# A change to a kernel

A Trainium2 kernel in raw Bass for eight cores. Each change is traced through the code before it is run; then its result is given, and at the end why.

## The inputs

From the reference program:

~~~python
D_MODEL = 2048
BATCH = 8
SEQ = 2048
DEPTH = 1
HEAD_DIM = 128
N_HEADS_A = 8
N_HEADS_B = 8
D_A = N_HEADS_A * HEAD_DIM
D_B = N_HEADS_B * HEAD_DIM
D_MIX = D_A + D_B
IDX_HEADS = 16
IDX_DIM = 64
DSA_TOPK_MAX = 256
MOBA_BLOCK = 256
MOBA_TOPK_MAX = 3
DSA_Q_CHUNK = 64
MOBA_Q_CHUNK = 16
RMS_EPS = 1e-6
NEG_INF = -1e30
COL_WIDTHS = [D_A, D_A, D_A, D_A,
              IDX_HEADS * IDX_DIM, IDX_DIM, IDX_HEADS,
              D_B, D_B, D_B, D_B]
D_IN = sum(COL_WIDTHS)
COL_SPLITS = [int(s) for s in np.cumsum(COL_WIDTHS)[:-1]]
def setup_inputs(seed: int = 0) -> dict:
    key = jax.random.key(seed)
    ks = jax.random.split(key, 12)
    nrm = jax.random.normal
    x = nrm(ks[0], (BATCH, SEQ, D_MODEL), jnp.float32)
    c = nrm(ks[1], (BATCH, D_MODEL), jnp.float32)
    w_ada = nrm(ks[2], (DEPTH, D_MODEL, 3 * D_MODEL), jnp.float32) * (0.5 * D_MODEL ** -0.5)
    b_ada = 0.01 * nrm(ks[3], (DEPTH, 3 * D_MODEL), jnp.float32)
    g_norm = 1.0 + 0.02 * nrm(ks[4], (DEPTH, D_MODEL), jnp.float32)
    w_in = nrm(ks[5], (DEPTH, D_MODEL, D_IN), jnp.float32) * D_MODEL ** -0.5
    q_norm_a = 1.0 + 0.02 * nrm(ks[6], (DEPTH, HEAD_DIM), jnp.float32)
    k_norm_a = 1.0 + 0.02 * nrm(ks[7], (DEPTH, HEAD_DIM), jnp.float32)
    k_norm_idx = 1.0 + 0.02 * nrm(ks[8], (DEPTH, IDX_DIM), jnp.float32)
    q_norm_b = 1.0 + 0.02 * nrm(ks[9], (DEPTH, HEAD_DIM), jnp.float32)
    k_norm_b = 1.0 + 0.02 * nrm(ks[10], (DEPTH, HEAD_DIM), jnp.float32)
    w_out = nrm(ks[11], (DEPTH, D_MIX, D_MODEL), jnp.float32) * D_MIX ** -0.5
    return {"x": x, "c": c, "w_ada": w_ada, "b_ada": b_ada, "g_norm": g_norm, "w_in": w_in,
            "q_norm_a": q_norm_a, "k_norm_a": k_norm_a, "k_norm_idx": k_norm_idx,
            "q_norm_b": q_norm_b, "k_norm_b": k_norm_b, "w_out": w_out}
~~~

## The kernel

This version passes the check below. Parts that the changes do not touch are left out, as marked.

~~~python
import numpy as np
import ml_dtypes
import concourse.bass as bass
import concourse.mybir as mybir
from contextlib import ExitStack
from concourse.bass_utils import run_bass_kernel_spmd
F32 = mybir.dt.float32
BF16 = mybir.dt.bfloat16
U8 = mybir.dt.uint8
AF = mybir.ActivationFunctionType
ALU = mybir.AluOpType
AX = mybir.AxisListType
L = 2048
D = 2048
NB = 16
DIN = 9296
NIT = 14
TOPK = 256
MASKV = -60000.0
EPS = 1e-6
NEG = -1.0e30
QB = ((0, 1024, 2048, 3072), (5200, 6224, 7248, 8272))
UNITS = (8, 9, 10, 11, 12, 13, 14, 15, 0, 1, 2, 3, 4, 5, 6, 7)
GROUPS = ("q0", "q1", "q2", "q3", "k0", "k1", "k2", "k3", "z0", "z1", "v0", "v1", "z2", "z3", "v2", "v3")
LAST_K = (3, 11, 23, 39)
SPAN = (128, 128, 256, 512, 512, 512, 512, 512)
class Sem:
    def __init__(self, name, step=1):
        self.name = name
        self.step = step
        self.handle = None
        self.count = 0
        self.value = {}
    def up(self, *event):
        self.count += self.step
        self.value[event] = self.count
        return self.handle, self.step
    def at(self, *event):
        return self.handle, self.value.get(event, 1)
class Dry:
    def _op(self, *args, **kwargs):
        return self
    then_inc = wait_ge = matmul = transpose = activation = dma_start = memset = max = _op
    tensor_copy = tensor_tensor = tensor_scalar = scalar_tensor_tensor = tensor_reduce = reciprocal = affine_select = _op
def chunks(n, w=512):
    return [(c0, min(w, n - c0)) for c0 in range(0, n, w)]
def mtoff(i):
    return 2048 * i - 64 * i * (i - 1)
def tiles():
    return [(j, i, (max(4 * j, i) - 4 * j) * 128) for j in range(4) for i in range(4 * j + 4)]
TILES = tiles()
def merged(*parts):
    total = [max(sum(c for c, _ in part), 1e-9) for part in parts]
    done = [0.0] * len(parts)
    at = [0] * len(parts)
    while any(at[i] < len(parts[i]) for i in range(len(parts))):
        i = min((i for i in range(len(parts)) if at[i] < len(parts[i])), key=lambda i: (done[i] + parts[i][at[i]][0] / 2) / total[i])
        cost, step = parts[i][at[i]]
        done[i] += cost
        at[i] += 1
        if step is not None:
            yield cost, step
# ... lines 63 to 77 left out
def index_scores(p):
    for tb in (p, 15 - p):
        for ch, (c0, cw) in enumerate(chunks(128 * (tb + 1))):
            cost = 0.06 + cw / 2400.0
            yield cost, ("L", tb, ch, 0)
            yield cost, ("L", tb, ch, 1)
            for h in range(16):
                if h < 14:
                    yield cost, ("L", tb, ch, h + 2)
                yield cost, ("A", tb, ch, h)
        if p < 7:
            yield 0.0, ("DG", p + 1 if tb == p else 14 - p)
def attention(p):
    ahead = 1 if p < 9 else 2
    yield 3.0, None
    for k in range(ahead):
        yield 0.25, ("S", k)
    yield 3.0, None
    for k, (j, i, c0) in enumerate(TILES):
        w = (512 - c0) / 512.0
        if k + ahead < 40:
            yield 0.22 * w + 0.1, ("S", k + ahead)
        yield 0.44 * w, ("PV", k)
        if k == LAST_K[j]:
            yield 1.0, None
            yield 0.0, ("D", j)
            yield 1.5, None
            yield 0.0, ("Y", j)
            if j < 3:
                yield 3.0, None
def bisection(p):
    yield 3.0, None
    yield 3.0, ("R",)
    for k in range(NIT):
        yield 3.6, ("B", k)
    for tb in (p - 1, 16 - p):
        yield 2.0, ("K", tb)
    yield 2.0, None
    for tb in (p - 1, 16 - p):
        for g in range((tb + 8) // 8):
            yield 2.5, ("MT", tb, g)
def gate_columns(p):
    for kh in range(16):
        yield 3.0, ("GA", p - 9, kh)
    yield 3.0, ("GM", p - 9)
def steps(p):
    fill = []
    if p < 16:
        fill = list(projections(p))
    if p < 8:
        fill = list(merged(fill, list(index_scores(p))))
    parts = [fill]
    if p >= 1:
        parts.append(list(attention(p)))
    if 1 <= p <= 8:
        parts.append(list(bisection(p)))
    if 9 <= p <= 12:
        parts.append(list(gate_columns(p)))
    return [step for _, step in merged(*[part for part in parts if part])] + ([("BM", 0), ("BM", 1)] if p < 8 else [])
ORDER = [steps(p) for p in range(17)]
RING = {}
for _p in range(17):
    for _s in ORDER[_p]:
        if _s[0] in ("S", "L", "N", "GT", "BM", "MT", "GM"):
            RING[(_p,) + _s] = len(RING)
LOGIT = {}
CHUNK = {}
for _p in range(8):
    for _s in ORDER[_p]:
        if _s[0] == "L":
            LOGIT[_s[1:]] = len(LOGIT)
        if _s[0] == "A" and _s[3] == 0:
            CHUNK[_s[1:3]] = len(CHUNK)
CHUNKS = list(CHUNK)
BANK = {}
PREV = {}
_user = {}
for _p in range(16):
    for _m in range(16):
        _b = 4 + _m % 2 if _p < 8 else (4, 5, 3)[(16 * (_p - 8) + _m) % 3]
        BANK[_p, _m] = _b
        PREV[_p, _m] = _user.get(_b)
        _user[_b] = (_p, _m)
def build_nc():
    nc = bass.Bass("TRN2", target_bir_lowering=False)
    def dram(n, s, dt=F32, kind="ExternalInput"):
        return nc.dram_tensor(n, s, dt, kind=kind).ap()
# ... lines 165 to 187 left out
    def sb(n, s, dt):
        return es.enter_context(nc.sbuf_tensor(n, s, dt))
    with es:
        hT_t = sb("hT", [128, 16 * 2048], BF16)
        RP_t = [sb("RP%d" % i, [128, 8192], BF16) for i in range(2)]
        W_t = sb("W", [128, 8192], BF16)
        stg_t = [sb("stg%d" % i, [128, 8 * 128], F32) for i in range(2)]
        mask_t = sb("mask", [128, 8704], BF16)
        bmT_t = sb("bmT", [128, 2048], BF16)
        RI = sb("RI", [128, 20480], BF16)
        M = sb("M", [128, 5760], BF16)
        P_t = sb("P", [128, 2048], BF16)
        sqt_t = sb("sqt", [128, 1024], BF16)
        sd = sb("sd", [128, 512], F32)[:, :]
        sd2 = sb("sd2", [128, 512], F32)[:, :]
        cbf = sb("cbf_s", [128, 512], BF16)
        pow2 = sb("pow2_s", [128, 32], F32)
        onesf = sb("onesf", [128, 128], F32)
        ksb = sb("ksb", [128, 8], BF16)[:, :]
        small = sb("small", [128, 432], F32)
        PS = [es.enter_context(nc.psum_tensor("ps%d" % i, [128, 512], F32))[:, :] for i in range(8)]
        acc, o_ps, den_ps = PS[3], PS[6], PS[7]
        hT = hT_t[:, :].rearrange("p (a t) -> p a t", a=16)
        qT, kT, szT = ([t[:, 2048 * r:2048 * (r + 1)] for t in RP_t] for r in range(3))
        vflat = [t[:, 6144:8192] for t in RP_t]
        Vv = [v.rearrange("p (a d) -> p a d", a=16) for v in vflat]
        W = [W_t[:, 2048 * r:2048 * (r + 1)].rearrange("p (a n) -> p a n", a=16) for r in range(4)]
        wwi = W[1][:, :, 0:16]
        stg = [t[:, :].rearrange("p (a n) -> p a n", a=8) for t in stg_t]
        accs = [RI[:, 4352 * i:4352 * (i + 1)].bitcast(F32) for i in range(2)]
        kiT = RI[:, 8704:10752]
        kiT_hi = RI[:, 10752:12800]
        qi = [RI[:, 12800 + 1024 * i:12800 + 1024 * (i + 1)].rearrange("p (a t) -> p a t", a=8) for i in range(2)]
        dgs = [RI[:, 14848 + 2048 * i:14848 + 2048 * (i + 1)].rearrange("p (h n) -> p h n", h=16) for i in range(2)]
        wtok = RI[:, 18944:19456].bitcast(F32).rearrange("p (a h) -> p a h", a=16)
        gtf = RI[:, 19456:19712].bitcast(F32)
        gt = gtf.rearrange("p (a n) -> p a n", a=16)
        m8 = RI[:, 19712:19968].bitcast(F32).rearrange("p (a n) -> p a n", a=16)
        past = RI[:, 19968:20224].bitcast(F32).rearrange("p (a n) -> p a n", a=16)
        mbt = RI[:, 20224:20352]
# ... lines 228 to 247 left out
        Pt = [P_t[:, i * 512:(i + 1) * 512] for i in range(4)]
# ... lines 249 to 251 left out
        ones_bf = cbf[:, 128:256]
# ... lines 253 to 278 left out
        t_ring = Sem("t_ring")
        t_acc = Sem("t_acc")
        t_pv = Sem("t_pv")
# ... lines 282 to 286 left out
        a_ring = Sem("a_ring")
        a_rs = Sem("a_rs")
        a_score = Sem("a_score")
        a_den = Sem("a_den")
        v_mod = Sem("v_mod")
        v_ada = Sem("v_ada")
        v_x = Sem("v_x")
        v_norm = Sem("v_norm")
        v_proj = Sem("v_proj")
        v_dg = Sem("v_dg")
        v_top = Sem("v_top")
        v_mask = Sem("v_mask")
        v_gate = Sem("v_gate")
        v_pm = Sem("v_pm")
        v_y = Sem("v_y")
        v_out = Sem("v_out")
        p_const = Sem("p_const")
        p_cast = Sem("p_cast")
        p_top = Sem("p_top")
        p_wo = Sem("p_wo")
        sems = [d_const, d_c, *d_ada, *d_x, *d_w, *d_qs, *d_qi, *d_ys, d_yr, *d_gada, d_gb, *d_xo, *d_out,
                t_mod, t_x, t_proj, t_ring, t_acc, t_pv, t_out, a_mod, a_x, a_proj, a_sq, a_ring, a_rs, a_score, a_den,
                v_mod, v_ada, v_x, v_norm, v_proj, v_dg, v_top, v_mask, v_gate, v_pm, v_y, v_out, p_const, p_cast, p_top, p_wo]
        def slab(n):
            if n < 8:
                return 4096 + 128 * n, 128, [(W[n % 4], 0, 128)], (("qi", n - 4, 3) if n >= 4 else None)
            if n == 8:
                return 5120, 80, [(W[0][:, :, 0:64], 0, 64), (W[0][:, :, 64:128], 0, 64), (wwi, 64, 80)], ("qi", 5, 3)
            p, i = divmod(n - 9, 4)
            r = (0, 1, 3, 2)[i]
            last = (p - 1, (3, 7, 13, 15)[i]) if p else (("ki", 3), ("wi", 15), ("qi", 7, 3), ("qi", 6, 3))[i]
            u = UNITS[p]
            return QB[u // 8][r] + 128 * (u % 8), 128, [(W[r], 0, 128)], last
        def block_of(tb):
            slot = 0 if tb < 8 else 1
            pair = tb if tb < 8 else 15 - tb
            c0 = 0 if tb < 8 else 128 * (pair + 1)
            return accs[pair % 2][:, c0:c0 + 128 * (tb + 1)], slot, c0
        def released(p, m):
            if PREV[p, m] is None:
                if BANK[p, m] == 3:
                    return a_score.at(*CHUNKS[-1])
                return v_norm.at("ki", 2 + m)
            pp, pm = PREV[p, m]
            g, i = GROUPS[pm][0], int(GROUPS[pm][1])
            if g == "z":
                return a_proj.at("z", pp, i)
            if g == "v":
                return v_proj.at("v", pp, i)
            return v_norm.at(pp, i + (4 if g == "k" else 0))
        def sp(e):
            def load(n):
                c0, ncol, casts, last = slab(n)
                for hf in range(2):
                    if n:
                        e.wait_ge(*p_cast.at(n - 1, hf))
                    e.dma_start(out=stg[hf][:, :, 0:ncol], in_=win_v[:, 8 * hf:8 * hf + 8, c0:c0 + ncol]).then_inc(*d_w[hf].up(n))
            def load_x(tb):
                e.dma_start(out=xs[tb % 8], in_=x_d[tb * 128:(tb + 1) * 128, :]).then_inc(*d_x[tb % 8].up(tb))
            def load_qi(tb):
                slot = 0 if tb < 8 else 1
                e.dma_start(out=qi[slot], in_=qi_v[:, :, tb * 128:(tb + 1) * 128]).then_inc(*d_qi[slot].up(tb))
            e.dma_start(out=c2, in_=c2_d).then_inc(*d_c.up())
            for n in range(32):
                q, r = divmod(n, 8)
                if n >= 8:
                    e.wait_ge(*v_ada.at(n - 8, 1))
                e.dma_start(out=adaw[n % 8], in_=wada_v[:, 2 * r:2 * r + 2, 1024 * q:1024 * (q + 1)]).then_inc(*d_ada[n % 8].up(n))
                if n == 4:
                    for dst, src in ((identf, identf_d), (cbf[:, :], cbf_d), (pow2[:, :], pow2_d), (biasc, biasc_d), (bsh, bsh_d),
                                     (bsc, bsc_d), (g2, g2_d), (gains, gains_d)):
                        e.dma_start(out=dst, in_=src).then_inc(*d_const.up("all"))
                if n in (12, 14, 16, 18):
                    load_x((n - 12) // 2)
# ... lines 361 to 379 left out
            def load_gate(n):
                q, kh = divmod(n, 16)
                if n >= 2:
                    e.wait_ge(*v_ada.at("gate", *divmod(n - 2, 16)))
                e.dma_start(out=gadaw[n % 2], in_=wada_d[kh * 128:(kh + 1) * 128, 4096 + 512 * q:4608 + 512 * q]).then_inc(*d_gada[n % 2].up(n))
# ... lines 385 to 419 left out
            def load_wo(cc):
                for hf in range(2):
                    e.wait_ge(*(p_wo.at(cc - 1, hf) if cc else p_cast.at(72, hf)))
                    e.dma_start(out=stg[hf], in_=wout_v[:, 8 * hf:8 * hf + 8, cc * 128:(cc + 1) * 128]).then_inc(*d_w[hf].up("wo", cc))
            for cc in range(4):
                load_wo(cc)
            for nt in range(64):
                dc, tb = divmod(nt, 16)
                sl = nt % 4
                if nt >= 4:
                    e.wait_ge(*v_out.at(nt - 4))
                else:
                    e.wait_ge(*d_ys[sl].at(7))
# ... lines 433 to 437 left out
        def pool(e):
            e.memset(onesf[:, :], 1.0).then_inc(*p_const.up("ones"))
            e.memset(epsc, EPS).then_inc(*p_const.up("eps"))
            def cast(n):
                c0, ncol, casts, last = slab(n)
                if last is not None:
                    e.wait_ge(*t_proj.at(*last))
                for hf in range(2):
                    e.wait_ge(*d_w[hf].at(n))
                    for dst, s0, s1 in casts:
                        e.tensor_copy(out=dst[:, 8 * hf:8 * hf + 8, :], in_=stg[hf][:, :, s0:s1]).then_inc(*p_cast.up(n, hf))
            for n in range(4):
                cast(n)
            e.wait_ge(*a_x.at("ss", 15))
            e.memset(bmT, 0.0).then_inc(*p_const.up("bmT"))
            e.wait_ge(*t_x.at(3, 15))
            e.wait_ge(*p_const.at("bmT"))
            e.memset(kiT_hi[0:64, :], 0.0).then_inc(*p_const.up("ki_hi"))
            e.wait_ge(*p_const.at("ki_hi"))
            e.memset(kiT[64:128, :], 0.0).then_inc(*p_const.up("ki"))
            e.wait_ge(*p_const.at("ki"))
            e.memset(past, NEG).then_inc(*p_const.up("neg"))
            e.wait_ge(*p_const.at("neg"))
            for n in range(1, 8):
                e.memset(past[:, 2 * n:2 * n + 2, 0:n], 0.0).then_inc(*p_const.up("past"))
            for n in range(4, 13):
                cast(n)
            for p in range(17):
                for s in ORDER[p]:
                    if s[0] == "W":
                        if p < 15:
                            cast(13 + 4 * p + s[1])
                    elif s[0] == "R":
                        for tb in (p - 1, 16 - p):
                            a, slot, c0 = block_of(tb)
                            e.wait_ge(*a_score.at(tb, tb // 4))
                            if tb >= 2:
                                e.wait_ge(*v_top.at("range", tb))
                            e.affine_select(out=a[:, tb * 128:(tb + 1) * 128], in_=a[:, tb * 128:(tb + 1) * 128], pattern=[[-1, 128]],
                                            compare_op=ALU.is_ge, fill=NEG, base=0, channel_multiplier=1).then_inc(*p_top.up(tb))
            e.wait_ge(*t_proj.at(15, 15))
            e.wait_ge(*a_ring.at(RING[12, "GM", 3]))
            for cc in range(16):
                for hf in range(2):
                    e.wait_ge(*d_w[hf].at("wo", cc))
                    e.tensor_tensor(out=wob[:, 8 * hf:8 * hf + 8, cc * 128:(cc + 1) * 128], in0=stg[hf],
                                    in1=gatebc[:, cc * 128:(cc + 1) * 128].unsqueeze(1).to_broadcast([128, 8, 128]),
                                    op=ALU.mult).then_inc(*p_wo.up(cc, hf))
        def act(e):
            e.wait_ge(*d_c.at())
            e.activation(out=sc, in_=c2, func=AF.Silu).then_inc(*a_mod.up("silu"))
            def sum_sq(tb):
                e.wait_ge(*d_x[tb % 8].at(tb))
                if tb:
                    e.wait_ge(*a_x.at("std", tb - 1))
                e.activation(out=xjunk, in_=xs[tb % 8], func=AF.Square, accum_out=ss[:, tb:tb + 1]).then_inc(*a_x.up("ss", tb))
                e.wait_ge(*a_x.at("ss", tb))
                e.activation(out=std[:, tb:tb + 1], in_=ss[:, tb:tb + 1], func=AF.Sqrt, bias=EPS, scale=1.0 / D).then_inc(*a_x.up("std", tb))
            nq = [0]
            def spill_qi(n):
                p, tc = qi_order[n]
                e.wait_ge(*a_proj.at("qi", p, tc))
                e.dma_start(out=qi_d[p, :, tc * 512:(tc + 1) * 512], in_=Pt[n % 4]).then_inc(*d_qs[n % 4].up(n))
            def take_qi(p, tc):
                n = nq[0]
                nq[0] += 1
                e.wait_ge(*t_proj.at("qi", p, tc))
                if n >= 4:
                    e.wait_ge(*d_qs[n % 4].at(n - 4))
                e.activation(out=Pt[n % 4], in_=PS[4 + n % 2], func=AF.Identity).then_inc(*a_proj.up("qi", p, tc))
                if n:
                    spill_qi(n - 1)
            for tb in range(4):
                sum_sq(tb)
            for dh in range(0, 16, 2):
                e.wait_ge(*t_x.at(0, dh))
                e.activation(out=xT0[:, :, dh * 128:(dh + 1) * 128], in_=PS[dh % 4].rearrange("p (t n) -> p t n", t=4),
                             func=AF.Identity).then_inc(*a_x.up("T", dh))
            e.wait_ge(*v_mod.at("A"))
            for G in range(4):
                for dh in range(0, 16, 2):
# ... lines 519 to 531 left out
            def rsqrt(src, ndim, before, done):
                if before is not None:
                    e.wait_ge(*v_norm.at(*before))
                e.activation(out=sd, in_=src, func=AF.Ln, bias=epsc, scale=1.0 / ndim).then_inc(*done)
            e.wait_ge(*p_const.at("eps"))
            for tc in range(4):
                e.wait_ge(*t_proj.at("ki", tc))
                if tc:
                    e.wait_ge(*t_mod.at("kin", tc - 1))
                e.activation(out=sqs[0], in_=PS[4 + tc % 2], func=AF.Square).then_inc(*a_sq.up("ki", tc))
                e.wait_ge(*t_mod.at("kin", tc))
                rsqrt(PS[6 + tc % 2], 64.0, ("ki", tc - 1) if tc else None, a_rs.up("ln", "ki", tc))
                e.wait_ge(*a_rs.at("ln", "ki", tc))
                e.activation(out=sd, in_=sd, func=AF.Exp, scale=-0.5).then_inc(*a_rs.up("ki", tc))
            for p in range(17):
                a = p - 1
                for s in ORDER[p]:
                    if s[0] == "S":
                        k = s[1]
                        j, i, c0 = TILES[k]
                        n = RING[p, "S", k]
                        h = UNITS[a] % 8
                        e.wait_ge(*t_ring.at(n))
                        if k >= 4:
                            e.wait_ge(*t_pv.at(a, k - 4))
                        elif a:
                            e.wait_ge(*t_pv.at(a - 1, k + 36))
                        else:
                            e.wait_ge(*d_qs[k].at(28 + k))
                        for r0 in range(0, 512, SPAN[h]):
                            lo, hi = max(c0, r0), r0 + SPAN[h]
                            if lo < hi:
                                bcol = h * 22 + (i - 4 * j - r0 // 128 + 18)
                                ins = e.activation(out=Pt[k % 4][:, lo:hi], in_=PS[n % 3][:, lo:hi], func=AF.Exp, bias=biasc[:, bcol:bcol + 1], scale=1.0)
                        ins.then_inc(*a_ring.up(n))
                    elif s[0] == "D":
                        j = s[1]
                        e.wait_ge(*t_pv.at(a, LAST_K[j]))
                        if j:
                            e.wait_ge(*v_y.at(a, j - 1))
                        elif a:
                            e.wait_ge(*v_y.at(a - 1, 3))
                        e.activation(out=sd2, in_=den_ps, func=AF.Ln).then_inc(*a_den.up("ln", a, j))
                        e.wait_ge(*a_den.at("ln", a, j))
                        e.activation(out=sd2, in_=sd2, func=AF.Exp, scale=-1.0).then_inc(*a_den.up(a, j))
                    elif s[0] == "H" and s[2] == 1 and s[1] < 8:
                        m = s[1]
                        e.wait_ge(*t_proj.at(p, m))
                        if m >= 2:
                            e.wait_ge(*t_ring.at(RING[p, "N", m - 2]))
                        elif p:
                            e.wait_ge(*t_ring.at(RING[p - 1, "N", m + 6]))
                        else:
                            e.wait_ge(*t_mod.at("kin", 3))
                        e.activation(out=sqs[m % 2], in_=PS[BANK[p, m]], func=AF.Square).then_inc(*a_sq.up(p, m))
                    elif s[0] == "N":
                        m = s[1]
                        n = RING[p, "N", m]
                        e.wait_ge(*t_ring.at(n))
                        rsqrt(PS[n % 3], 128.0, (p, m - 1) if m else ((p - 1, 7) if p else ("ki", 3)), a_ring.up(n))
                        e.wait_ge(*a_ring.at(n))
                        e.activation(out=sd, in_=sd, func=AF.Exp, scale=-0.5).then_inc(*a_rs.up(p, m))
                    elif s[0] == "Z":
                        for tc in (2 * s[1], 2 * s[1] + 1):
                            m = GROUPS.index("z%d" % tc)
                            e.wait_ge(*t_proj.at(p, m))
                            if p >= 2:
                                e.wait_ge(*v_y.at(p - 2, 3))
                            e.activation(out=szT[p % 2][:, tc * 512:(tc + 1) * 512], in_=PS[BANK[p, m]], func=AF.Silu).then_inc(*a_proj.up("z", p, tc))
                    elif s[0] == "L":
                        tb, ch, h = s[1:]
                        n, nl = RING[p, "L", tb, ch, h], LOGIT[tb, ch, h]
                        cw = min(512, 128 * (tb + 1) - 512 * ch)
                        e.wait_ge(*t_ring.at(n))
                        if nl >= 3:
                            e.wait_ge(*t_acc.at(nl - 3))
                        e.activation(out=rts[nl % 3][:, 0:cw], in_=PS[n % 3][:, 0:cw], func=AF.Relu).then_inc(*a_ring.up(n))
                    elif s[0] == "A" and s[3] == 15:
                        tb, ch = s[1:3]
# ... lines 611 to 613 left out
                        if p >= 2:
                            e.wait_ge(*v_mask.at(p - 2))
                            e.wait_ge(*v_mask.at(17 - p))
                        e.activation(out=sa[:, ch * 512:ch * 512 + cw], in_=acc[:, 0:cw], func=AF.Identity).then_inc(*a_score.up(tb, ch))
                    elif s[0] == "GT":
                        n = RING[p, "GT"]
                        e.wait_ge(*t_ring.at(n))
                        if p:
                            e.wait_ge(*v_gate.at(p - 1, "mb"))
                        e.activation(out=gtf, in_=PS[n % 3][:, 0:128], func=AF.Identity).then_inc(*a_ring.up(n))
                    elif s[0] == "BM":
                        g = s[1]
# ... lines 626 to 652 left out
        def dve(e):
            e.wait_ge(*a_mod.at("silu"))
            def accumulate(n):
                q, r = divmod(n, 8)
                part = adas[:, 1024 * q:1024 * (q + 1)]
                e.wait_ge(*d_ada[n % 8].at(n))
                for i in range(2):
                    kh = 2 * r + i
                    if kh:
                        e.wait_ge(*(v_ada.at(n, 0) if i else v_ada.at(n - 1, 1)))
                        e.scalar_tensor_tensor(out=part, in0=adaw[n % 8][:, i, :], scalar=sc[:, kh:kh + 1], in1=part, op0=ALU.mult,
                                               op1=ALU.add).then_inc(*v_ada.up(n, i))
                    else:
                        e.tensor_scalar(out=part, in0=adaw[n % 8][:, 0, :], scalar1=sc[:, 0:1], scalar2=None, op0=ALU.mult).then_inc(*v_ada.up(n, i))
            def scale_x(tb):
                e.wait_ge(*a_x.at("std", tb))
                e.reciprocal(out=rstd[:, tb:tb + 1], in_=std[:, tb:tb + 1]).then_inc(*v_x.up("rstd", tb))
                e.wait_ge(*v_x.at("rstd", tb))
                e.tensor_scalar(out=xs[tb % 8], in0=xs[tb % 8], scalar1=rstd[:, tb:tb + 1], scalar2=None, op0=ALU.mult).then_inc(*v_x.up("xn", tb))
# ... lines 672 to 710 left out
                e.tensor_copy(out=wtok[:, tb, :], in_=PS[6 + tb % 2][:, 0:16]).then_inc(*v_proj.up("wi", tb))
            def build_dg(tb):
                slot = 0 if tb < 8 else 1
                if tb in (0, 15):
                    e.wait_ge(*v_proj.at("wi", 15))
                else:
                    old = tb - 1 if tb < 8 else tb + 1
                    e.wait_ge(*t_acc.at(LOGIT[old, old // 4, 15]))
                e.tensor_tensor(out=dgs[slot], in0=ident_bf.unsqueeze(1).to_broadcast([128, 16, 128]),
                                in1=wtok[:, tb, :].unsqueeze(2).to_broadcast([128, 16, 128]), op=ALU.mult).then_inc(*v_dg.up(tb))
# ... lines 721 to 737 left out
            for p in range(17):
                a = p - 1
                par = p % 2
                for s in ORDER[p]:
                    if s[0] == "N":
# ... lines 743 to 748 left out
                        dst = (qT[par] if n < 4 else kT[par])[:, (n % 4) * 512:(n % 4 + 1) * 512]
                        e.scalar_tensor_tensor(out=dst, in0=PS[BANK[p, n]], scalar=gcol, in1=sd, op0=ALU.mult, op1=ALU.mult).then_inc(*v_norm.up(p, n))
                    elif s[0] == "H" and s[2] == 1 and GROUPS[s[1]][0] == "v":
                        m = s[1]
                        g = int(GROUPS[m][1])
                        e.wait_ge(*t_proj.at(p, m))
                        e.tensor_copy(out=vflat[par][:, g * 512:(g + 1) * 512], in_=PS[BANK[p, m]]).then_inc(*v_proj.up("v", p, g))
                    elif s[0] == "KS":
                        e.wait_ge(*v_norm.at(p, 7))
                        e.tensor_reduce(out=ksum, in_=kT[par].rearrange("p (n s) -> p n s", n=8), axis=AX.X, op=ALU.add).then_inc(*v_gate.up(p, "ksum"))
                        e.wait_ge(*v_gate.at(p, "ksum"))
                        if p:
                            e.wait_ge(*t_ring.at(RING[p - 1, "GT"]))
                        e.tensor_copy(out=ksb, in_=ksum).then_inc(*v_gate.up(p, "ksb"))
                    elif s[0] == "GS":
                        e.wait_ge(*p_const.at("past"))
                        e.wait_ge(*a_ring.at(RING[p, "GT"]))
                        e.tensor_tensor(out=gt, in0=gt, in1=past, op=ALU.add).then_inc(*v_gate.up(p, "gt"))
                        e.wait_ge(*v_gate.at(p, "gt"))
                        for tb in range(NB):
                            e.max(out=m8[:, tb, :], in_=gt[:, tb, :]).then_inc(*v_gate.up(p, "m8", tb))
                        e.wait_ge(*v_gate.at(p, "m8", 15))
                        e.tensor_tensor(out=gt, in0=gt, in1=m8[:, :, 2:3].to_broadcast([128, 16, 8]), op=ALU.is_lt).then_inc(*v_gate.up(p, "lt"))
                        e.wait_ge(*v_gate.at(p, "lt"))
                        if p:
                            e.wait_ge(*t_ring.at(RING[p - 1, "BM", 1]))
                        e.tensor_scalar(out=mbt, in0=gtf, scalar1=MASKV, scalar2=None, op0=ALU.mult).then_inc(*v_gate.up(p, "mb"))
                    elif s[0] == "S" and p >= 9:
                        k = s[1]
                        j, i, c0 = TILES[k]
                        mo = mtoff(i) + (max(4 * j, i) - i) * 128
                        if p == 9 and k == 0:
                            e.wait_ge(*a_ring.at(RING[8, "MT", 8, 1]))
                        e.wait_ge(*a_ring.at(RING[p, "S", k]))
                        e.tensor_tensor(out=Pt[k % 4][:, c0:512], in0=Pt[k % 4][:, c0:512], in1=maskv[:, mo:mo + 512 - c0],
                                        op=ALU.mult).then_inc(*v_pm.up(a, k))
                    elif s[0] == "Y":
                        j = s[1]
                        e.wait_ge(*a_den.at(a, j))
                        e.tensor_tensor(out=sd2, in0=sd2, in1=szT[a % 2][:, j * 512:(j + 1) * 512], op=ALU.mult).then_inc(*v_y.up("w", a, j))
                        if p <= 8:
                            dst = yb[j]
                            if p >= 2:
                                e.wait_ge(*d_ys[j].at(a - 1))
                        else:
                            dst = yTa[:, UNITS[a], j * 512:(j + 1) * 512]
                            if p == 9 and j == 0:
                                for tb in (7, 8):
                                    e.wait_ge(*v_mask.at(tb))
                                    e.wait_ge(*t_ring.at(RING[8, "MT", tb, tb // 8]))
                        e.wait_ge(*v_y.at("w", a, j))
                        e.tensor_tensor(out=dst, in0=o_ps, in1=sd2, op=ALU.mult).then_inc(*v_y.up(a, j))
                    elif s[0] == "DG":
                        build_dg(s[1])
                    elif s[0] == "R":
                        for tb in (p - 1, 16 - p):
                            score_range(tb)
                        for tb in (p - 1, 16 - p):
                            e.wait_ge(*p_top.at(tb))
                        if p >= 2:
                            for tb in (p - 2, 17 - p):
                                e.wait_ge(*t_ring.at(RING[p - 1, "MT", tb, tb // 8]))
                    elif s[0] == "B":
                        k = s[1]
                        pair = [tb for tb in (p - 1, 16 - p) if tb >= 2]
                        for tb in pair:
                            sa, slot, c0 = block_of(tb)
                            r = scr[slot]
                            e.wait_ge(*v_top.at("mid", tb, k - 1))
                            e.tensor_scalar(out=junk[:, c0:c0 + 128 * (tb + 1)], in0=sa, scalar1=r["mid"], scalar2=None,
                                            op0=ALU.is_ge, op1=ALU.add, accum_out=r["cnt"]).then_inc(*v_top.up("cnt", tb, k))
                        for tb in pair:
                            r = scr[0 if tb < 8 else 1]
                            e.wait_ge(*v_top.at("cnt", tb, k))
                            e.tensor_scalar(out=r["uu"], in0=r["cnt"], scalar1=TOPK - 0.5, scalar2=0.5, op0=ALU.is_gt,
                                            op1=ALU.subtract).then_inc(*v_top.up("uu", tb, k))
                        for tb in pair:
                            r = scr[0 if tb < 8 else 1]
                            e.wait_ge(*v_top.at("uu", tb, k))
                            e.scalar_tensor_tensor(out=r["mid"], in0=r["uu"], scalar=r["steps"][:, k:k + 1], in1=r["mid"], op0=ALU.mult,
                                                   op1=ALU.add).then_inc(*v_top.up("mid", tb, k))
                    elif s[0] == "K":
                        tb = s[1]
                        sa, slot, c0 = block_of(tb)
                        r = scr[slot]
                        if tb >= 2:
                            e.wait_ge(*v_top.at("mid", tb, NIT - 1))
                            e.tensor_tensor(out=r["thr"], in0=r["mid"], in1=r["steps"][:, NIT:NIT + 1], op=ALU.subtract).then_inc(*v_top.up("thr", tb))
                        e.wait_ge(*v_top.at("thr", tb))
                        e.tensor_scalar(out=mtok[:, c0:c0 + 128 * (tb + 1)], in0=sa, scalar1=r["thr"], scalar2=None,
                                        op0=ALU.is_ge).then_inc(*v_mask.up(tb))
                    elif s[0] == "GA":
                        q, kh = s[1:]
                        n = 16 * q + kh
                        e.wait_ge(*d_gada[n % 2].at(n))
                        if kh:
                            e.wait_ge(*v_ada.at("gate", q, kh - 1))
                            e.scalar_tensor_tensor(out=gadas, in0=gadaw[n % 2], scalar=sc[:, kh:kh + 1], in1=gadas, op0=ALU.mult,
                                                   op1=ALU.add).then_inc(*v_ada.up("gate", q, kh))
                        else:
                            if q:
                                e.wait_ge(*t_ring.at(RING[p - 1, "GM", q - 1]))
                            e.tensor_scalar(out=gadas, in0=gadaw[n % 2], scalar1=sc[:, 0:1], scalar2=None, op0=ALU.mult).then_inc(*v_ada.up("gate", q, kh))
            for nt in range(64):
# ... lines 853 to 861 left out
        def pe(e):
            def column_sums(q):
                e.wait_ge(*v_ada.at(8 * q + 7, 1))
                for j in range(8 * q, 8 * q + 8):
                    ins = e.matmul(out=PS[6 + j // 16][:, j % 16:j % 16 + 1], lhsT=adas[:, j * 128:(j + 1) * 128], rhs=onesf[:, 0:1], start=True, stop=True)
                ins.then_inc(*t_mod.up("T", q))
# ... lines 868 to 871 left out
            def transposes(G):
                for tb in range(4 * G, 4 * G + 4):
                    e.wait_ge(*v_x.at("xn", tb))
                for dh in range(16):
                    if dh >= 4:
                        e.wait_ge(*(a_x, v_x)[dh % 2].at(G if G else "T", dh - 4))
                    elif G:
                        e.wait_ge(*(a_x, v_x)[dh % 2].at(G - 1 if G > 1 else "T", dh + 12))
                    for tb in range(4 * G, 4 * G + 4):
                        ins = e.transpose(out=PS[dh % 4][:, (tb % 4) * 128:(tb % 4 + 1) * 128], in_=xs[tb % 8][:, dh * 128:(dh + 1) * 128],
                                          identity=identf)
                    ins.then_inc(*t_x.up(G, dh))
            nq = [0]
            def index_query(p, tc):
                n = nq[0]
                nq[0] += 1
                e.wait_ge(*p_cast.at(p, 1))
                if n >= 2:
                    e.wait_ge(*a_proj.at("qi", *qi_order[n - 2]))
                for dh in range(16):
                    ins = e.matmul(out=PS[4 + n % 2], lhsT=W[p % 4][:, dh, :], rhs=hT[:, dh, tc * 512:(tc + 1) * 512], start=(dh == 0), stop=(dh == 15))
                ins.then_inc(*t_proj.up("qi", p, tc))
# ... lines 894 to 927 left out
            def ring(p, *s):
                n = RING[(p,) + s]
                if n >= 3:
                    e.wait_ge(*a_ring.at(n - 3))
                return n, PS[n % 3]
            for p in range(17):
                a = p - 1
                grp = UNITS[a] // 8 if p else 1
                for s in ORDER[p]:
                    if s[0] == "H":
# ... lines 938 to 941 left out
                        if hf == 0:
                            e.wait_ge(*released(p, m))
                            if i == 0:
                                e.wait_ge(*p_cast.at(9 + 4 * p + "qkzv".index(g), 1))
                        if g == "v":
                            for tb in (4 * i + 2 * hf, 4 * i + 2 * hf + 1):
# ... lines 948 to 955 left out
                    elif s[0] == "N":
                        n, bank = ring(p, *s)
                        e.wait_ge(*a_sq.at(p, s[1]))
                        e.matmul(out=bank, lhsT=ones_bf, rhs=sqs[s[1] % 2], start=True, stop=True).then_inc(*t_ring.up(n))
                    elif s[0] == "S":
                        k = s[1]
# ... lines 962 to 964 left out
                        if k == 0:
                            e.wait_ge(*v_norm.at(a, 7))
                        ins = e.matmul(out=bank[:, c0:512], lhsT=kT[a % 2][:, i * 128:(i + 1) * 128], rhs=qT[a % 2][:, tlo * 128:(4 * j + 4) * 128],
                                       start=True, stop=(grp == 0))
                        if grp == 1:
                            b = i // 2
                            gl = max(tlo, 2 * b + 2)
                            diag = i >= 4 * j
                            if gl < 4 * j + 4:
                                if k == 0:
                                    e.wait_ge(*a_ring.at(RING[a, "BM", 1]))
                                ins = e.matmul(out=bank[:, (gl - 4 * j) * 128:512], lhsT=ident_bf[:, b:b + 1].to_broadcast([128, 128]),
                                               rhs=bmT[:, gl * 128:(4 * j + 4) * 128], start=False, stop=not diag)
                            if diag:
                                ins = e.matmul(out=bank[:, (i - 4 * j) * 128:(i - 4 * j + 1) * 128], lhsT=ident_bf, rhs=ctri, start=False, stop=True)
                        ins.then_inc(*t_ring.up(n))
                    elif s[0] == "PV":
                        k = s[1]
                        j, i, c0 = TILES[k]
                        if grp == 0:
                            e.wait_ge(*v_pm.at(a, k))
                        else:
                            e.wait_ge(*a_ring.at(RING[p, "S", k]))
                        if i == 0:
                            if j:
                                e.wait_ge(*v_y.at(a, j - 1))
                            else:
                                e.wait_ge(*v_proj.at("v", a, 3))
                                e.wait_ge(*(v_y.at(a - 1, 3) if a else v_proj.at("wi", 15)))
                        e.matmul(out=o_ps[:, c0:512], lhsT=Vv[a % 2][:, i, :], rhs=Pt[k % 4][:, c0:512], start=(i == 0), stop=(i == 4 * j + 3))
                        e.matmul(out=den_ps[:, c0:512], lhsT=ones_bf, rhs=Pt[k % 4][:, c0:512], start=(i == 0),
                                 stop=(i == 4 * j + 3)).then_inc(*t_pv.up(a, k))
                    elif s[0] == "L":
                        tb, ch, h = s[1:]
                        cw = min(512, 128 * (tb + 1) - 512 * ch)
                        n, bank = ring(p, *s)
                        slot = 0 if tb < 8 else 1
                        if ch == 0 and h == 0:
                            e.wait_ge(*d_qi[slot].at(tb))
                        e.matmul(out=bank[:, 0:cw], lhsT=qi[slot][:, h // 2, :], rhs=(kiT, kiT_hi)[h % 2][:, ch * 512:ch * 512 + cw],
                                 start=True, stop=True).then_inc(*t_ring.up(n))
                    elif s[0] == "A":
                        tb, ch, h = s[1:]
                        cw = min(512, 128 * (tb + 1) - 512 * ch)
                        nl = LOGIT[tb, ch, h]
                        if h == 0:
                            e.wait_ge(*v_dg.at(tb))
                            if CHUNK[tb, ch]:
                                e.wait_ge(*a_score.at(*CHUNKS[CHUNK[tb, ch] - 1]))
                        e.wait_ge(*a_ring.at(RING[p, "L", tb, ch, h]))
                        e.matmul(out=acc[:, 0:cw], lhsT=dgs[0 if tb < 8 else 1][:, h, :], rhs=rts[nl % 3][:, 0:cw], start=(h == 0),
                                 stop=(h == 15)).then_inc(*t_acc.up(nl))
                    elif s[0] == "GT":
                        n, bank = ring(p, *s)
                        e.wait_ge(*v_gate.at(p, "ksb"))
                        for tb in range(NB):
                            ins = e.matmul(out=bank[:, tb * 8:(tb + 1) * 8], lhsT=qT[p % 2][:, tb * 128:(tb + 1) * 128], rhs=ksb, start=True, stop=True)
                        ins.then_inc(*t_ring.up(n))
                    elif s[0] == "BM":
                        n, bank = ring(p, *s)
                        e.wait_ge(*v_gate.at(p, "mb"))
                        for i in range(8):
                            tb = 8 * s[1] + i
                            ins = e.transpose(out=bank[0:8, i * 64:(i + 1) * 64].bitcast(BF16), in_=mbt[:, tb * 8:(tb + 1) * 8], identity=ident_bf)
                        ins.then_inc(*t_ring.up(n))
                    elif s[0] == "MT":
                        tb, g = s[1:]
                        n, bank = ring(p, *s)
                        c0 = 0 if tb < 8 else 128 * (16 - tb)
                        e.wait_ge(*v_mask.at(tb))
                        for i in range(8 * g, min(8 * g + 8, tb + 1)):
                            ins = e.transpose(out=bank[:, (i - 8 * g) * 64:(i - 8 * g + 1) * 64].bitcast(BF16),
                                              in_=mtok[:, c0 + i * 128:c0 + (i + 1) * 128], identity=ident_bf)
                        ins.then_inc(*t_ring.up(n))
                    elif s[0] == "GM":
                        q = s[1]
                        n, bank = ring(p, *s)
                        e.wait_ge(*v_ada.at("gate", q, 15))
                        e.wait_ge(*d_gb.at())
                        e.matmul(out=bank, lhsT=onesf[:, :], rhs=gadas, start=True, stop=False)
                        e.matmul(out=bank, lhsT=onesf[0:1, :], rhs=gatebc[0:1, q * 512:(q + 1) * 512], start=False, stop=True).then_inc(*t_ring.up(n))
            e.wait_ge(*v_y.at(15, 3))
            e.wait_ge(*d_yr.at("all"))
            for nt in range(64):
# ... lines 1049 to 1059 left out
        for s in sems:
            s.count = 0
            s.handle = es.enter_context(nc.semaphore(s.name))
# ... lines 1063 to 1069 left out
def _consts():
    identf = np.eye(128, dtype=np.float32)
    pow2 = np.tile((2.0 ** -(np.arange(32) + 1.0)).astype(np.float32)[None, :], (128, 1))
# ... lines 1073 to 1110 left out
_NC_CACHE = {}
def kernel(**inputs):
    if "nc" not in _NC_CACHE:
        _NC_CACHE["nc"] = build_nc()
    nc = _NC_CACHE["nc"]
    maps = _in_maps(inputs)
    res = run_bass_kernel_spmd(nc, maps, core_ids=list(range(8)))
    out = np.stack([np.asarray(r["out"], np.float32) for r in res.results], axis=0)
    return out
~~~

## The check

Each version is built for the chip and then run in the instruction-level simulator with its race detector on. The run must end, and the outputs must be finite and agree with the reference within bounds. A version can fail by a data race, a semaphore race, a deadlock, NaN or inf, wrong values, a read of memory that it has not written, or a refusal by the build. The simulator fills memory that was never written with NaN and refuses most reads of bytes that still belong to an earlier tile.

## Change 1, to the kernel above

~~~diff
--- before.py
+++ after.py
@@ -98,13 +98,13 @@
         if k + ahead < 40:
             yield 0.22 * w + 0.1, ("S", k + ahead)
         yield 0.44 * w, ("PV", k)
-        if k == LAST_K[j]:
-            yield 1.0, None
-            yield 0.0, ("D", j)
-            yield 1.5, None
-            yield 0.0, ("Y", j)
-            if j < 3:
-                yield 3.0, None
+        for jj in range(4):
+            if k == min(LAST_K[jj] + 2, 39):
+                if jj == 3:
+                    yield 3.0, None
+                yield 0.9, ("D", jj)
+                yield 1.5, None
+                yield 0.0, ("Y", jj)
 def bisection(p):
     yield 3.0, None
     yield 3.0, ("R",)
@@ -138,7 +138,7 @@
 RING = {}
 for _p in range(17):
     for _s in ORDER[_p]:
-        if _s[0] in ("S", "L", "N", "GT", "BM", "MT", "GM"):
+        if _s[0] in ("S", "L", "N", "GT", "BM", "MT", "GM", "D"):
             RING[(_p,) + _s] = len(RING)
 LOGIT = {}
 CHUNK = {}
@@ -203,10 +203,11 @@
         cbf = sb("cbf_s", [128, 512], BF16)
         pow2 = sb("pow2_s", [128, 32], F32)
         onesf = sb("onesf", [128, 128], F32)
+        dacc = sb("dacc", [128, 512], F32)[:, :]
         ksb = sb("ksb", [128, 8], BF16)[:, :]
         small = sb("small", [128, 432], F32)
         PS = [es.enter_context(nc.psum_tensor("ps%d" % i, [128, 512], F32))[:, :] for i in range(8)]
-        acc, o_ps, den_ps = PS[3], PS[6], PS[7]
+        acc, o_ps = PS[3], PS[6:8]
         hT = hT_t[:, :].rearrange("p (a t) -> p a t", a=16)
         qT, kT, szT = ([t[:, 2048 * r:2048 * (r + 1)] for t in RP_t] for r in range(3))
         vflat = [t[:, 6144:8192] for t in RP_t]
@@ -304,9 +305,10 @@
         p_cast = Sem("p_cast")
         p_top = Sem("p_top")
         p_wo = Sem("p_wo")
+        p_den = Sem("p_den")
         sems = [d_const, d_c, *d_ada, *d_x, *d_w, *d_qs, *d_qi, *d_ys, d_yr, *d_gada, d_gb, *d_xo, *d_out,
                 t_mod, t_x, t_proj, t_ring, t_acc, t_pv, t_out, a_mod, a_x, a_proj, a_sq, a_ring, a_rs, a_score, a_den,
-                v_mod, v_ada, v_x, v_norm, v_proj, v_dg, v_top, v_mask, v_gate, v_pm, v_y, v_out, p_const, p_cast, p_top, p_wo]
+                v_mod, v_ada, v_x, v_norm, v_proj, v_dg, v_top, v_mask, v_gate, v_pm, v_y, v_out, p_const, p_cast, p_top, p_wo, p_den]
         def slab(n):
             if n < 8:
                 return 4096 + 128 * n, 128, [(W[n % 4], 0, 128)], (("qi", n - 4, 3) if n >= 4 else None)
@@ -467,6 +469,23 @@
                     if s[0] == "W":
                         if p < 15:
                             cast(13 + 4 * p + s[1])
+                    elif s[0] == "S":
+                        k = s[1]
+                        j, i, c0 = TILES[k]
+                        u = p - 1
+                        if p >= 9:
+                            e.wait_ge(*v_pm.at(u, k))
+                        else:
+                            e.wait_ge(*a_ring.at(RING[p, "S", k]))
+                        if i:
+                            e.wait_ge(*p_den.at(u, k - 1))
+                            e.tensor_tensor(out=dacc[:, c0:512], in0=dacc[:, c0:512], in1=Pt[k % 4][:, c0:512], op=ALU.add).then_inc(*p_den.up(u, k))
+                        else:
+                            if j:
+                                e.wait_ge(*t_ring.at(RING[p, "D", j - 1]))
+                            elif u:
+                                e.wait_ge(*t_ring.at(RING[p - 1, "D", 3]))
+                            e.tensor_copy(out=dacc, in_=Pt[k % 4]).then_inc(*p_den.up(u, k))
                     elif s[0] == "R":
                         for tb in (p - 1, 16 - p):
                             a, slot, c0 = block_of(tb)
@@ -554,8 +573,10 @@
                         e.wait_ge(*t_ring.at(n))
                         if k >= 4:
                             e.wait_ge(*t_pv.at(a, k - 4))
+                            e.wait_ge(*p_den.at(a, k - 4))
                         elif a:
                             e.wait_ge(*t_pv.at(a - 1, k + 36))
+                            e.wait_ge(*p_den.at(a - 1, k + 36))
                         else:
                             e.wait_ge(*d_qs[k].at(28 + k))
                         for r0 in range(0, 512, SPAN[h]):
@@ -566,13 +587,14 @@
                         ins.then_inc(*a_ring.up(n))
                     elif s[0] == "D":
                         j = s[1]
-                        e.wait_ge(*t_pv.at(a, LAST_K[j]))
+                        n = RING[p, "D", j]
+                        e.wait_ge(*t_ring.at(n))
                         if j:
                             e.wait_ge(*v_y.at(a, j - 1))
                         elif a:
                             e.wait_ge(*v_y.at(a - 1, 3))
-                        e.activation(out=sd2, in_=den_ps, func=AF.Ln).then_inc(*a_den.up("ln", a, j))
-                        e.wait_ge(*a_den.at("ln", a, j))
+                        e.activation(out=sd2, in_=PS[n % 3], func=AF.Ln).then_inc(*a_ring.up(n))
+                        e.wait_ge(*a_ring.at(n))
                         e.activation(out=sd2, in_=sd2, func=AF.Exp, scale=-1.0).then_inc(*a_den.up(a, j))
                     elif s[0] == "H" and s[2] == 1 and s[1] < 8:
                         m = s[1]
@@ -797,7 +819,8 @@
                                     e.wait_ge(*v_mask.at(tb))
                                     e.wait_ge(*t_ring.at(RING[8, "MT", tb, tb // 8]))
                         e.wait_ge(*v_y.at("w", a, j))
-                        e.tensor_tensor(out=dst, in0=o_ps, in1=sd2, op=ALU.mult).then_inc(*v_y.up(a, j))
+                        e.wait_ge(*t_pv.at(a, LAST_K[j]))
+                        e.tensor_tensor(out=dst, in0=o_ps[j % 2], in1=sd2, op=ALU.mult).then_inc(*v_y.up(a, j))
                     elif s[0] == "DG":
                         build_dg(s[1])
                     elif s[0] == "R":
@@ -986,14 +1009,18 @@
                         else:
                             e.wait_ge(*a_ring.at(RING[p, "S", k]))
                         if i == 0:
-                            if j:
-                                e.wait_ge(*v_y.at(a, j - 1))
+                            if j >= 2:
+                                e.wait_ge(*v_y.at(a, j - 2))
                             else:
                                 e.wait_ge(*v_proj.at("v", a, 3))
-                                e.wait_ge(*(v_y.at(a - 1, 3) if a else v_proj.at("wi", 15)))
-                        e.matmul(out=o_ps[:, c0:512], lhsT=Vv[a % 2][:, i, :], rhs=Pt[k % 4][:, c0:512], start=(i == 0), stop=(i == 4 * j + 3))
-                        e.matmul(out=den_ps[:, c0:512], lhsT=ones_bf, rhs=Pt[k % 4][:, c0:512], start=(i == 0),
+                                e.wait_ge(*(v_y.at(a - 1, j + 2) if a else v_proj.at("wi", 15)))
+                        e.matmul(out=o_ps[j % 2][:, c0:512], lhsT=Vv[a % 2][:, i, :], rhs=Pt[k % 4][:, c0:512], start=(i == 0),
                                  stop=(i == 4 * j + 3)).then_inc(*t_pv.up(a, k))
+                    elif s[0] == "D":
+                        j = s[1]
+                        n, bank = ring(p, *s)
+                        e.wait_ge(*p_den.at(a, LAST_K[j]))
+                        e.matmul(out=bank, lhsT=onesf[:, :], rhs=dacc, start=True, stop=True).then_inc(*t_ring.up(n))
                     elif s[0] == "L":
                         tb, ch, h = s[1:]
                         cw = min(512, 128 * (tb + 1) - 512 * ch)
~~~

### Trace

1. The hunks in order.
- `attention`: D and Y of group jj now follow PV at k = min(LAST_K+2, 39), i.e. 5, 13, 25, 39. The costs change.
- `RING`: "D" becomes a ring user of PS[0..2].
- SBUF: `dacc`, [128, 512] fp32. `o_ps` becomes PS[6:8] and `den_ps` goes.
- Semaphore `p_den` is added and listed in `sems`.
- Pool: a new "S" branch sums Pt into dacc.
- Act S: extra p_den waits. Act D: reads PS[n % 3] and raises a_ring.
- DVE Y: a t_pv wait, and reads o_ps[j % 2].
- PE: PV loses the ones matmul and its v_y waits change. A new "D" matmul is added.

2. Space. In bytes per partition: hT 65536, RP 32768, W 16384, stg 8192, mask 17408, bmT 4096, RI 40960, M 11520, P 4096, sqt 2048, sd and sd2 4096, cbf 1024, pow2 128, onesf 512, dacc 2048, ksb 16, small 1728. The sum is 212560. The Trainium skill puts the usable space at 224 − 16, about 208 KiB, which is about 212,800. That leaves about 250 bytes, and rounding ksb up to 32 costs only 16. It fits unless an unseen line allocates more. PSUM stays at eight tensors.

3. Operands. Pool reads Pt (SBUF bf16) and reads and writes dacc (SBUF fp32), with no PSUM operand. The D matmul is fp32 by fp32, K = 128, 512 columns, one bank, the same kind as the GM matmul on onesf. Its out is PSUM, and Act then reads PSUM. All legal.

4. dacc contents. For i = 0, c0 = max(4j, 0) − 4j = 0, so `e.tensor_copy(out=dacc, in_=Pt[k % 4])` fills all 512 columns. Later tiles add only c0:512, the columns that S wrote. For j = 0, k = 1, 2, 3 have c0 = 128, 256, 384. Nothing unwritten is read, and the sum equals the old bf16 ones matmul with fp32 accumulation.

5. Masked phases. UNITS[8] = 0, so p ≥ 9 is grp 0, where DVE multiplies Pt by the mask. Pool waits `v_pm.at(u, k)` there and a_ring otherwise, so it sums the same values as PV uses.

6. dacc ordering. The cores of Pool are not ordered by program order, but each core touches its own partitions, and the add also waits `p_den.at(u, k - 1)`. k−1 lies in the same group because i ≥ 1. PE D waits `p_den.at(a, LAST_K[j])`. The next copy waits t_ring of D(j−1), or of D 3 in phase p−1 when j = 0. For u = 0, j = 0 there is no earlier user. RAW and WAR are closed.

7. Pt reuse. Act S(k) overwrites Pt[k % 4], last read by PV and Pool for k−4. It waits t_pv and p_den for (a, k−4), or (a−1, k+36), for example k = 0 waits tile 36, slot 0. In phase 1, k < 4 waits d_qs. Closed.

8. Ring. D is numbered in ORDER, PE and Act meet it in ORDER, and each raises its count once. `ring` waits a_ring(n−3) before refilling PS[n % 3]. Act's Ln raises a_ring on completion, so the bank is released only after it is read. The Exp waits a_ring(n), replacing the removed "ln" event. No other wait on the "ln" event of a_den remains in the printed lines.

9. o_ps banks. Group j uses PS[6 + j % 2]. j = 2 waits v_y(a, 0), j = 3 waits v_y(a, 1), j = 0 and 1 wait v_y(a−1, 2) and v_y(a−1, 3). In phase 1 both wait wi 15, the last DVE read of PS[7], with PS[6] read just before at wi 14. Y now waits `t_pv.at(a, LAST_K[j])` itself, replacing what a_den implied. DVE reading bank 6 while PE writes bank 7 is a different bank, so no collision. Each bank starts its group with start=True on 512 columns.

10. sd2. Act D(j) waits v_y(a, j−1) or v_y(a−1, 3). DVE scales it after a_den(a, j). One writer at a time.

11. Removed waits and old readers of qT, kT and V. Unit p's buffers replace unit p−2's. DVE's Y 3 in phase p−1 waits t_pv(p−2, 39), before DVE's writes in phase p. Z waits v_y(p−2, 3). Still covered.

12. Deadlock. The one forward wait: Pool at S(LAST_K+1) waits D(j−1), which comes later in ORDER. For j−1 = 0: Pool at S(4) waits D 0, issued after PV(5). Before it PE needs S(4), S(5), S(6), and S(7) with ahead = 2. Act S(7) waits p_den of tile 3, already done; S(8) comes after D. PV(4) and PV(5) need only a_ring or v_pm, and v_y of the last phase. The cases 12 and 24 have the same form: Act S(15) needs tile 11, S(27) needs 23. No cycle there.

13. Could R fall in that window, where DVE waits p_top from a stuck Pool? Bisection totals 3+3+50.4+4+2+7.5 = 69.9, so R has key 4.5/69.9 = 0.064. Attention totals about 45.1, S(0) has key 3.125/45.1 = 0.069, S(4) about 0.18 and D 0 about 0.23. R goes before S(0), so Pool is not in the window.

14. Could a Pool W cast in the window matter? Only next-phase H and SP's `load` wait on that p_cast. SP's step order and `projections` are left out. The windows span about 0.18–0.23, 0.34–0.40 and 0.58–0.63 of a phase. A stuck SP would have to withhold d_qi or d_gada that PE or DVE needs inside one of these short spans. GA steps are about 0.06 apart, so at most about one falls inside. No printed line shows such a cycle; this stays a residual risk.

15. Group ends. PV(12) waits v_y(a, 0), produced after k = 5; PV(24) waits v_y(a, 1), after k = 13. D 2 and Y 2 at k = 25 precede D 3 at 39. Phase p+1's first tile needs D 3, which is in the previous ORDER. Event names used in `at` match those in `up`, so the default of 1 does not arise.

16. Weighing. Nothing fails in the printed lines. The riskiest new access is Pool's copy into dacc against D's read, closed by `e.wait_ge(*t_ring.at(RING[p, "D", j - 1]))`. The remaining doubts are the margin of about 250 bytes and the residual risk of step 14. The forecast is that the version passes.

Verdict before the run: it passes the check (chance of passing: 82 in 100).

### Result

The version passed the check. It also gave the right result on a Trainium2 chip.

## Why change 1 passed

A near version deadlocked:

~~~text
DeadlockException: Deadlock detected!
simulate(): machine quiescent with 5 timeline(s) still parked — deadlock:
  Core 0: ACT waits for PL, PL waits for PE, PE waits for ACT.
  Core 0: ACT is stuck at I-17660 (EventSemaphore, just before kernel.py:588): p_den (Sem173) is 12 and must be >= 13. PL I-28066 (TensorCopy, kernel.py:490) would add 1, but comes 1 instruction after I-28065, where PL is stuck; 627 more instructions would add to it.
[cut]
~~~

From that version to this one:

~~~diff
--- before.py
+++ after.py
@@ -100,10 +100,8 @@
         yield 0.44 * w, ("PV", k)
         for jj in range(4):
-            if k == min(LAST_K[jj] + (4 if jj else 3), 39):
+            if k == min(LAST_K[jj] + 2, 39):
                 if jj == 3:
                     yield 3.0, None
-                yield 0.9, ("DS", jj)
-                yield 1.0, None
-                yield 0.0, ("D", jj)
+                yield 0.9, ("D", jj)
                 yield 1.5, None
                 yield 0.0, ("Y", jj)
@@ -141,5 +139,5 @@
 for _p in range(17):
     for _s in ORDER[_p]:
-        if _s[0] in ("S", "L", "N", "GT", "BM", "MT", "GM", "DS"):
+        if _s[0] in ("S", "L", "N", "GT", "BM", "MT", "GM", "D"):
             RING[(_p,) + _s] = len(RING)
 LOGIT = {}
@@ -485,7 +483,7 @@
                         else:
                             if j:
-                                e.wait_ge(*t_ring.at(RING[p, "DS", j - 1]))
+                                e.wait_ge(*t_ring.at(RING[p, "D", j - 1]))
                             elif u:
-                                e.wait_ge(*t_ring.at(RING[p - 1, "DS", 3]))
+                                e.wait_ge(*t_ring.at(RING[p - 1, "D", 3]))
                             e.tensor_copy(out=dacc, in_=Pt[k % 4]).then_inc(*p_den.up(u, k))
                     elif s[0] == "R":
@@ -590,5 +588,5 @@
                     elif s[0] == "D":
                         j = s[1]
-                        n = RING[p, "DS", j]
+                        n = RING[p, "D", j]
                         e.wait_ge(*t_ring.at(n))
                         if j:
@@ -1019,5 +1017,5 @@
                         e.matmul(out=o_ps[j % 2][:, c0:512], lhsT=Vv[a % 2][:, i, :], rhs=Pt[k % 4][:, c0:512], start=(i == 0),
                                  stop=(i == 4 * j + 3)).then_inc(*t_pv.up(a, k))
-                    elif s[0] == "DS":
+                    elif s[0] == "D":
                         j = s[1]
                         n, bank = ring(p, *s)
~~~

The weak place is the forward wait that the change adds. Pool's copy of the first tile of a group, `e.tensor_copy(out=dacc, in_=Pt[k % 4])`, waits for the previous group's sum on PE, which `attention` yields later. Act's `e.wait_ge(*p_den.at(a, k - 4))` first needs that copy at tile LAST_K + 5. So D should come before S(LAST_K + 5); placed later, it is reached only if nothing before it on PE waits for Act at or past that tile.

`if k == min(LAST_K[jj] + 2, 39):` keeps that. PE has then issued scores up to LAST_K + 2 + `ahead`, at most LAST_K + 4. Act's S(7), S(15) and S(27) need tiles 3, 11 and 23, all in the old group.

In the near version DS 1 came at k = 15, after S(16) with `ahead` 1. S(16) waits for tile 12, whose count in unit 0 is 13. The message shows this: p_den is 12 and must reach 13, and Pool's TensorCopy stands one instruction past its stop. The 627 others agree: 16 × 40 − 13.

PE's link to ACT is not named. Likely DS 1 itself, or a merged step between S(16) and DS 1, waits on an Act count such as `a_ring`, through `ring` or an "A" step, for S(16) or an entry that Act reaches only after it. The rule comes from the code; the message confirms the cycle.

The trace in hindsight. The forecast was right. Step 12's list of what PV(4) needs leaves out `v_proj.at("v", a, 3)`, which PV(0) has already waited for. Step 12 decided it: it names Pool's wait on a later D and shows that Act's S(7), S(15) and S(27) need only tiles 3, 11 and 23. The near version's stop at tile 12 is the same wait with the sum yielded two tiles later. Recounted: 212560 bytes with about 250 to spare, 69.9 for bisection and about 45.1 for attention.

Step 14 rested on `projections` and the left-out SP order, and step 2 on no unseen allocation. The pass settles both for the check, and the correct chip run shows that this build also fits and ends there. Step 16 named the copy against D's read as the riskiest access; its closing wait is the one that the near version's cycle runs through.

To carry over. When a sum over a rotating buffer is moved to another engine and its read is delayed in the step order, find the first producer step that needs a slot which the next group's first tile must release. Check that the delayed read is issued before that step, at the largest look-ahead.
